# Prompt attention, selected and window branches: the value matmuls' output shape and the per-head normalise, gate and accumulate step on the Vector engine

A Trainium2 kernel in raw Bass, reviewed for correctness before it was run.

## The reference

~~~python
import jax
import jax.numpy as jnp
from jax import lax
import numpy as np
D_MODEL = 1024
BATCH = 1
SEQ = 1024
DEPTH = 1
DEC_BATCH = 8
DEC_SEQ = 4
PAST_LEN = 512
PAGE_SIZE = 128
NSA_HEADS = 8
NSA_KV_HEADS = 2
NSA_GROUP = NSA_HEADS // NSA_KV_HEADS
NSA_HEAD_DIM = 64
NSA_WIDTH = NSA_HEADS * NSA_HEAD_DIM
NSA_KV_WIDTH = NSA_KV_HEADS * NSA_HEAD_DIM
CMP_BLOCK = 32
CMP_STRIDE = 16
CMP_HIDDEN = 2 * NSA_HEAD_DIM
SEL_BLOCK = 64
SEL_TOPN = 16
WINDOW = 512
GLA_HEADS = 4
GLA_KEY_WIDTH = D_MODEL // 2
GLA_VAL_WIDTH = D_MODEL
GLA_DK = GLA_KEY_WIDTH // GLA_HEADS
GLA_DV = GLA_VAL_WIDTH // GLA_HEADS
GLA_GATE_RANK = 16
GLA_GATE_TAU = 16.0
GLA_CHUNK = 32
Q_BLOCK = 128
NORM_EPS = 1e-6
NEG_INF = -1e30
TINY = 1e-30
FORCE_BONUS = 1e4
IN_SIZES = (NSA_WIDTH, 6 * NSA_KV_WIDTH, 3 * NSA_HEADS, NSA_WIDTH, GLA_KEY_WIDTH, GLA_KEY_WIDTH, GLA_VAL_WIDTH, GLA_GATE_RANK, GLA_VAL_WIDTH, 2 * D_MODEL)
D_IN = NSA_WIDTH * 2 + 6 * NSA_KV_WIDTH + 3 * NSA_HEADS + 2 * GLA_KEY_WIDTH + 2 * GLA_VAL_WIDTH + GLA_GATE_RANK + 2 * D_MODEL
kernel_name = 'hybrid_nsa_gla_gated_merge_step'
F32 = jnp.float32
def _split_offsets():
    return tuple(int(o) for o in np.cumsum(np.array(IN_SIZES))[:-1])
def rms_norm(x, g):
    xf = x.astype(F32)
    xf = xf * lax.rsqrt(jnp.mean(xf * xf, axis=-1, keepdims=True) + NORM_EPS)
    return xf.astype(x.dtype) * g
def alibi_slopes():
    h = jnp.arange(1, NSA_HEADS + 1, dtype=F32)
    return jnp.exp2(-8.0 * h / NSA_HEADS).reshape(NSA_KV_HEADS, NSA_GROUP)
def alibi_bias(slopes, dist):
    return -slopes[:, :, None, None] * dist[..., None, None, :, :].astype(F32)
def masked_softmax(s, mask):
    s = jnp.where(mask, s, NEG_INF)
    p = jnp.where(mask, jnp.exp(s - jnp.max(s, axis=-1, keepdims=True)), 0.0)
    return p / jnp.maximum(jnp.sum(p, axis=-1, keepdims=True), TINY)
def attend(q, k, v, bias, mask):
    scale = q.shape[-1] ** -0.5
    s = jnp.einsum('...qgrd,...kgd->...grqk', q.astype(F32), k.astype(F32)) * scale + bias
    p = masked_softmax(s, mask)
    o = jnp.einsum('...grqk,...kgd->...qgrd', p, v.astype(F32))
    return o, p
def compress_blocks(x, pe, w1, w2):
    B, L, G, hd = x.shape
    n_cmp = (L - CMP_BLOCK) // CMP_STRIDE + 1
    idx = np.arange(n_cmp)[:, None] * CMP_STRIDE + np.arange(CMP_BLOCK)[None, :]
    blocks = x[:, idx] + pe[:, None, :]
    flat = blocks.transpose(0, 1, 3, 2, 4).reshape(B, n_cmp, G, CMP_BLOCK * hd)
    return jax.nn.silu(flat @ w1) @ w2
def cmp_block_end(L):
    n_cmp = (L - CMP_BLOCK) // CMP_STRIDE + 1
    return np.arange(n_cmp) * CMP_STRIDE + CMP_BLOCK - 1
def sel_overlap(n_cmp, n_sel):
    cs = np.arange(n_cmp)[:, None] * CMP_STRIDE
    ss = np.arange(n_sel)[None, :] * SEL_BLOCK
    ov = np.clip(np.minimum(cs + CMP_BLOCK, ss + SEL_BLOCK) - np.maximum(cs, ss), 0, None)
    return jnp.asarray((ov / CMP_BLOCK).astype(np.float32))
def to_sel_blocks(x):
    B, L, G, hd = x.shape
    n_sel = -(-L // SEL_BLOCK)
    xp = jnp.pad(x, ((0, 0), (0, n_sel * SEL_BLOCK - L), (0, 0), (0, 0)))
    return xp.reshape(B, n_sel, SEL_BLOCK, G, hd)
def nsa_cmp_slc(q, q_pos, kc, vc, cmp_end, ks_blocks, vs_blocks, slopes):
    B, Tq, G, R, hd = q.shape
    dist_c = q_pos[:, None] - cmp_end[None, :]
    o_cmp, p_cmp = attend(q, kc, vc, alibi_bias(slopes, dist_c), (dist_c >= 0)[None, None])
    n_sel = ks_blocks.shape[1]
    imp = jnp.einsum('bgrqc,cs->bgqs', p_cmp, sel_overlap(kc.shape[1], n_sel))
    blk = np.arange(n_sel)
    valid = blk[None, :] * SEL_BLOCK <= q_pos[:, None]
    forced = (blk[None, :] == 0) | (blk[None, :] == q_pos[:, None] // SEL_BLOCK)
    score = jnp.where(valid, imp + jnp.where(forced, FORCE_BONUS, 0.0), NEG_INF)
    _, idx = lax.top_k(score, min(SEL_TOPN, n_sel))
    n = idx.shape[-1]
    bi = jnp.arange(B)[:, None, None, None]
    gi = jnp.arange(G)[None, :, None, None]
    kg = ks_blocks.transpose(0, 3, 1, 2, 4)[bi, gi, idx].reshape(B, G, Tq, n * SEL_BLOCK, hd)
    vg = vs_blocks.transpose(0, 3, 1, 2, 4)[bi, gi, idx].reshape(B, G, Tq, n * SEL_BLOCK, hd)
    kpos = (idx[..., None] * SEL_BLOCK + jnp.arange(SEL_BLOCK)).reshape(B, G, Tq, n * SEL_BLOCK)
    dist_s = q_pos[None, None, :, None] - kpos
    s = (jnp.einsum('bqgrd,bgqkd->bgrqk', q.astype(F32), kg.astype(F32)) * hd ** -0.5
         - slopes[None, :, :, None, None] * dist_s[:, :, None].astype(F32))
    p = masked_softmax(s, (dist_s >= 0)[:, :, None])
    o_slc = jnp.einsum('bgrqk,bgqkd->bqgrd', p, vg.astype(F32))
    return o_cmp, o_slc
def window_attend(q, k, v, q_pos, k_pos, slopes):
    dist = q_pos[..., :, None] - k_pos[..., None, :]
    mask = (dist >= 0) & (dist < WINDOW) & (k_pos[..., None, :] >= 0)
    o, _ = attend(q, k, v, alibi_bias(slopes, dist), mask[..., None, None, :, :])
    return o
def window_prompt(q, k, v, slopes):
    B, T = k.shape[:2]
    nqb = T // Q_BLOCK
    band = np.arange(nqb)[:, None] * Q_BLOCK + np.arange(WINDOW + Q_BLOCK)[None, :]
    pad = ((0, 0), (WINDOW, 0), (0, 0), (0, 0))
    kb = jnp.pad(k, pad)[:, band]
    vb = jnp.pad(v, pad)[:, band]
    qb = q.reshape(B, nqb, Q_BLOCK, NSA_KV_HEADS, NSA_GROUP, NSA_HEAD_DIM)
    o = window_attend(qb, kb, vb, np.arange(T).reshape(nqb, Q_BLOCK), band - WINDOW, slopes)
    return o.reshape(B, T, NSA_KV_HEADS, NSA_GROUP, NSA_HEAD_DIM)
def gla_chunked(q, k, v, log_a, s0, chunk):
    B, T, H, dk = q.shape
    dv = v.shape[-1]
    n = T // chunk
    def to_chunks(a):
        return a.astype(F32).reshape(B, n, chunk, H, a.shape[-1]).transpose(1, 0, 2, 3, 4)
    qc, kc, vc, gc = to_chunks(q), to_chunks(k), to_chunks(v), to_chunks(log_a)
    b = jnp.cumsum(gc, axis=2)
    b_last = b[:, :, -1:]
    q_dec = qc * jnp.exp(b)
    k_inv = kc * jnp.exp(-b)
    k_tail = kc * jnp.exp(b_last - b)
    causal = np.tril(np.ones((chunk, chunk), dtype=bool))
    a_intra = jnp.where(causal, jnp.einsum('nbihd,nbjhd->nbhij', q_dec, k_inv), 0.0)
    o_intra = jnp.einsum('nbhij,nbjhv->nbihv', a_intra, vc)
    def step(S, xs):
        qd, kt, vv, bl = xs
        o_inter = jnp.einsum('bihd,bhdv->bihv', qd, S)
        S = jnp.exp(bl[:, 0])[..., None] * S + jnp.einsum('bjhd,bjhv->bhdv', kt, vv)
        return S, o_inter
    s_final, o_inter = lax.scan(step, s0.astype(F32), (q_dec, k_tail, vc, b_last))
    o = (o_intra + o_inter).transpose(1, 0, 2, 3, 4).reshape(B, T, H, dv)
    return o, s_final
def mixer_inputs(h, w_in, a_up, a_b):
    B, T, _ = h.shape
    (q, kv, gate, z_a, q_g, k_g, v_g, a_low, z_b, merge) = jnp.split(h @ w_in, _split_offsets(), axis=-1)
    q = q.reshape(B, T, NSA_KV_HEADS, NSA_GROUP, NSA_HEAD_DIM)
    kv = kv.reshape(B, T, 6, NSA_KV_HEADS, NSA_HEAD_DIM)
    gate = jax.nn.sigmoid(gate.astype(F32)).reshape(B, T, 3, NSA_KV_HEADS, NSA_GROUP)
    q_g = q_g.reshape(B, T, GLA_HEADS, GLA_DK) * GLA_DK ** -0.5
    k_g = k_g.reshape(B, T, GLA_HEADS, GLA_DK)
    v_g = v_g.reshape(B, T, GLA_HEADS, GLA_DV)
    log_a = (jax.nn.log_sigmoid((a_low @ a_up + a_b).astype(F32)) / GLA_GATE_TAU).reshape(B, T, GLA_HEADS, GLA_DK)
    return (q, kv[:, :, 0], kv[:, :, 1], kv[:, :, 2], kv[:, :, 3], kv[:, :, 4], kv[:, :, 5],
            gate, z_a, q_g, k_g, v_g, log_a, z_b, merge)
def mixer_outputs(x, o_cmp, o_slc, o_win, gate, z_a, o_gla, z_b, merge, gla_g, w_ba, w_bb, w_out):
    B, T, _ = x.shape
    o_nsa = gate[:, :, 0, :, :, None] * o_cmp + gate[:, :, 1, :, :, None] * o_slc + gate[:, :, 2, :, :, None] * o_win
    o_nsa = o_nsa.reshape(B, T, NSA_WIDTH).astype(x.dtype) * jax.nn.silu(z_a)
    o_g = o_gla * lax.rsqrt(jnp.mean(o_gla * o_gla, axis=-1, keepdims=True) + NORM_EPS)
    o_g = (o_g.astype(x.dtype) * gla_g).reshape(B, T, GLA_VAL_WIDTH) * jax.nn.silu(z_b)
    g_a, g_b = jnp.split(merge, 2, axis=-1)
    mix = jax.nn.sigmoid(g_a) * (o_nsa @ w_ba) + jax.nn.sigmoid(g_b) * (o_g @ w_bb)
    return x + mix @ w_out
def prompt_layer(x, lp, slopes):
    (g_norm, w_in, pk_pe, pk_w1, pk_w2, pv_pe, pv_w1, pv_w2, a_up, a_b, gla_g, w_ba, w_bb, w_out) = lp
    B, T, _ = x.shape
    h = rms_norm(x, g_norm)
    (q, k_cmp, v_cmp, k_slc, v_slc, k_win, v_win, gate, z_a, q_g, k_g, v_g, log_a, z_b, merge) = mixer_inputs(h, w_in, a_up, a_b)
    kc = compress_blocks(k_cmp, pk_pe, pk_w1, pk_w2)
    vc = compress_blocks(v_cmp, pv_pe, pv_w1, pv_w2)
    cmp_end = cmp_block_end(T)
    ks_blocks = to_sel_blocks(k_slc)
    vs_blocks = to_sel_blocks(v_slc)
    nqb = T // Q_BLOCK
    qb = q.reshape(B, nqb, Q_BLOCK, NSA_KV_HEADS, NSA_GROUP, NSA_HEAD_DIM).swapaxes(0, 1)
    posb = jnp.arange(T, dtype=jnp.int32).reshape(nqb, Q_BLOCK)
    def block_fn(args):
        qq, pp = args
        return nsa_cmp_slc(qq, pp, kc, vc, cmp_end, ks_blocks, vs_blocks, slopes)
    o_cmp, o_slc = lax.map(block_fn, (qb, posb))
    o_cmp = o_cmp.swapaxes(0, 1).reshape(B, T, NSA_KV_HEADS, NSA_GROUP, NSA_HEAD_DIM)
    o_slc = o_slc.swapaxes(0, 1).reshape(B, T, NSA_KV_HEADS, NSA_GROUP, NSA_HEAD_DIM)
    o_win = window_prompt(q, k_win, v_win, slopes)
    s0 = jnp.zeros((B, GLA_HEADS, GLA_DK, GLA_DV), F32)
    o_gla, s_gla = gla_chunked(q_g, k_g, v_g, log_a, s0, GLA_CHUNK)
    y = mixer_outputs(x, o_cmp, o_slc, o_win, gate, z_a, o_gla, z_b, merge, gla_g, w_ba, w_bb, w_out)
    keep = min(WINDOW, T)
    return y, (k_cmp, v_cmp, k_slc, v_slc, k_win[:, T - keep:], v_win[:, T - keep:], s_gla)
def gather_pages(pool, page_table):
    rows = pool[page_table]
    return rows.reshape(page_table.shape[0], page_table.shape[1] * pool.shape[1], pool.shape[2], pool.shape[3])
def sample_layer(x, lp, slopes, pk_cmp, pv_cmp, pk_slc, pv_slc, buf_k, buf_v, s_prev, page_table):
    (g_norm, w_in, pk_pe, pk_w1, pk_w2, pv_pe, pv_w1, pv_w2, a_up, a_b, gla_g, w_ba, w_bb, w_out) = lp
    DB, DS, _ = x.shape
    past = page_table.shape[1] * pk_cmp.shape[1]
    h = rms_norm(x, g_norm)
    (q, k_cmp, v_cmp, k_slc, v_slc, k_win, v_win, gate, z_a, q_g, k_g, v_g, log_a, z_b, merge) = mixer_inputs(h, w_in, a_up, a_b)
    q_pos = past + np.arange(DS)
    kc_all = jnp.concatenate([gather_pages(pk_cmp, page_table), k_cmp], axis=1)
    vc_all = jnp.concatenate([gather_pages(pv_cmp, page_table), v_cmp], axis=1)
    L = past + DS
    kc = compress_blocks(kc_all, pk_pe, pk_w1, pk_w2)
    vc = compress_blocks(vc_all, pv_pe, pv_w1, pv_w2)
    ks_blocks = to_sel_blocks(jnp.concatenate([gather_pages(pk_slc, page_table), k_slc], axis=1))
    vs_blocks = to_sel_blocks(jnp.concatenate([gather_pages(pv_slc, page_table), v_slc], axis=1))
    o_cmp, o_slc = nsa_cmp_slc(q, q_pos, kc, vc, cmp_block_end(L), ks_blocks, vs_blocks, slopes)
    w_buf = buf_k.shape[1]
    keys_w = jnp.concatenate([buf_k, k_win], axis=1)
    vals_w = jnp.concatenate([buf_v, v_win], axis=1)
    k_pos = past - w_buf + np.arange(w_buf + DS)
    o_win = window_attend(q, keys_w, vals_w, q_pos, k_pos, slopes)
    o_gla, s_gla = gla_chunked(q_g, k_g, v_g, log_a, s_prev, DS)
    y = mixer_outputs(x, o_cmp, o_slc, o_win, gate, z_a, o_gla, z_b, merge, gla_g, w_ba, w_bb, w_out)
    return y, (k_cmp, v_cmp, k_slc, v_slc, keys_w[:, DS:], vals_w[:, DS:], s_gla)
def setup_inputs(seed: int = 0) -> dict:
    key = jax.random.key(seed)
    ks = jax.random.split(key, 32)
    n_pages = PAST_LEN // PAGE_SIZE
    n_used = DEC_BATCH * n_pages
    n_pool = n_used + n_used // 4
    w_buf = min(WINDOW, PAST_LEN)
    G, hd = NSA_KV_HEADS, NSA_HEAD_DIM
    def nrm(k, shape, scale):
        return scale * jax.random.normal(k, shape, F32)
    pool_shape = (DEPTH, n_pool, PAGE_SIZE, G, hd)
    page_table = jax.random.permutation(ks[0], n_pool)[:n_used].reshape(DEC_BATCH, n_pages).astype(jnp.int32)
    return {
        'x_prompt': nrm(ks[1], (BATCH, SEQ, D_MODEL), 1.0),
        'x_sample': nrm(ks[2], (DEC_BATCH, DEC_SEQ, D_MODEL), 1.0),
        'cache_k_cmp': nrm(ks[3], pool_shape, 1.0),
        'cache_v_cmp': nrm(ks[4], pool_shape, 1.0),
        'cache_k_slc': nrm(ks[5], pool_shape, 1.0),
        'cache_v_slc': nrm(ks[6], pool_shape, 1.0),
        'cache_k_win': nrm(ks[7], (DEPTH, DEC_BATCH, w_buf, G, hd), 1.0),
        'cache_v_win': nrm(ks[8], (DEPTH, DEC_BATCH, w_buf, G, hd), 1.0),
        'state_gla': nrm(ks[9], (DEPTH, DEC_BATCH, GLA_HEADS, GLA_DK, GLA_DV), 1.0),
        'page_table': page_table,
        'norm_g': 1.0 + nrm(ks[10], (DEPTH, D_MODEL), 0.1),
        'w_in': nrm(ks[11], (DEPTH, D_MODEL, D_IN), D_MODEL ** -0.5),
        'phi_k_pe': nrm(ks[12], (DEPTH, CMP_BLOCK, hd), 0.1),
        'phi_k_w1': nrm(ks[13], (DEPTH, CMP_BLOCK * hd, CMP_HIDDEN), (CMP_BLOCK * hd) ** -0.5),
        'phi_k_w2': nrm(ks[14], (DEPTH, CMP_HIDDEN, hd), CMP_HIDDEN ** -0.5),
        'phi_v_pe': nrm(ks[15], (DEPTH, CMP_BLOCK, hd), 0.1),
        'phi_v_w1': nrm(ks[16], (DEPTH, CMP_BLOCK * hd, CMP_HIDDEN), (CMP_BLOCK * hd) ** -0.5),
        'phi_v_w2': nrm(ks[17], (DEPTH, CMP_HIDDEN, hd), CMP_HIDDEN ** -0.5),
        'gla_alpha_up': nrm(ks[18], (DEPTH, GLA_GATE_RANK, GLA_KEY_WIDTH), GLA_GATE_RANK ** -0.5),
        'gla_alpha_b': nrm(ks[19], (DEPTH, GLA_KEY_WIDTH), 0.1),
        'gla_norm_g': 1.0 + nrm(ks[20], (DEPTH, GLA_DV), 0.1),
        'w_branch_a': nrm(ks[21], (DEPTH, NSA_WIDTH, D_MODEL), NSA_WIDTH ** -0.5),
        'w_branch_b': nrm(ks[22], (DEPTH, GLA_VAL_WIDTH, D_MODEL), GLA_VAL_WIDTH ** -0.5),
        'w_out': nrm(ks[23], (DEPTH, D_MODEL, D_MODEL), D_MODEL ** -0.5),
        'final_norm_g': 1.0 + nrm(ks[24], (D_MODEL,), 0.1),
    }
def reference(x_prompt, x_sample, cache_k_cmp, cache_v_cmp, cache_k_slc, cache_v_slc, cache_k_win, cache_v_win,
              state_gla, page_table, norm_g, w_in, phi_k_pe, phi_k_w1, phi_k_w2, phi_v_pe, phi_v_w1, phi_v_w2,
              gla_alpha_up, gla_alpha_b, gla_norm_g, w_branch_a, w_branch_b, w_out, final_norm_g):
    slopes = alibi_slopes()
    y_p, y_s = x_prompt, x_sample
    prompt_new, sample_new = [], []
    for l in range(DEPTH):
        lp = (norm_g[l], w_in[l], phi_k_pe[l], phi_k_w1[l], phi_k_w2[l], phi_v_pe[l], phi_v_w1[l], phi_v_w2[l],
              gla_alpha_up[l], gla_alpha_b[l], gla_norm_g[l], w_branch_a[l], w_branch_b[l], w_out[l])
        y_p, st_p = prompt_layer(y_p, lp, slopes)
        y_s, st_s = sample_layer(y_s, lp, slopes, cache_k_cmp[l], cache_v_cmp[l], cache_k_slc[l], cache_v_slc[l],
                                 cache_k_win[l], cache_v_win[l], state_gla[l], page_table)
        prompt_new.append(st_p)
        sample_new.append(st_s)
    y_prompt = rms_norm(y_p, final_norm_g)
    y_sample = rms_norm(y_s, final_norm_g)
    (p_k_cmp, p_v_cmp, p_k_slc, p_v_slc, p_k_win, p_v_win, p_gla) = [jnp.stack(t) for t in zip(*prompt_new)]
    (s_k_cmp, s_v_cmp, s_k_slc, s_v_slc, s_k_win, s_v_win, s_gla) = [jnp.stack(t) for t in zip(*sample_new)]
    return (y_prompt, y_sample, p_k_cmp, p_v_cmp, p_k_slc, p_v_slc, p_k_win, p_v_win, p_gla,
            s_k_cmp, s_v_cmp, s_k_slc, s_v_slc, s_k_win, s_v_win, s_gla)
_drawn_inputs = setup_inputs
def setup_inputs(seed=0):
    import zlib
    import numpy as np
    out = dict(_drawn_inputs(seed))
    spreads = {}
    factors = {'cache_k_cmp': 4.797,
     'phi_k_pe': 8.0,
     'phi_k_w1': 4.198,
     'phi_k_w2': 4.131,
     'phi_v_pe': 6.509}
    for name, (base, spread) in spreads.items():
        noise = np.random.default_rng([zlib.crc32(name.encode()), seed]).standard_normal(out[name].shape)
        drawn = base * np.exp(spread * noise) if base else spread * noise
        out[name] = jnp.asarray(drawn.astype(out[name].dtype))
    for name, factor in factors.items():
        out[name] = (out[name] * factor).astype(out[name].dtype)
    return out
~~~

## The kernel before

This version passed the check below.

Parts that the change does not touch are left out, as marked.

~~~python
from contextlib import ExitStack
import concourse.bass as bass
from concourse import mybir
F32 = mybir.dt.float32
I32 = mybir.dt.int32
ALU = mybir.AluOpType
ACT = mybir.ActivationFunctionType
AX = mybir.AxisListType.X
P = 128
D = 1024
KT = D // P
SEQ = 1024
PT = SEQ // P
DB, DS = 8, 4
ST = DB * DS
TILES = PT + 1
TOK = SEQ + ST
NF = TOK // 3
PAST, PAGE, NPAGES, NPOOL = 512, 128, 4, 40
H, G, R, HD = 8, 2, 4, 64
CB, CS, SB_POS = 32, 16, 32
NCP = (SEQ - CB) // CS + 1
NCS = (PAST + DS - CB) // CS + 1
WIN = 512
GH, DK, DV = 4, 128, 256
RANK, TAU = 16, 16.0
CH = 32
EPS, BIG, TINY = 1e-6, 1e30, 1e-30
NSLOT = 4
C_Q, C_KV, C_GATE, C_ZA = 0, 512, 1280, 1304
C_QG, C_KG, C_VG, C_AL, C_ZB, C_MRG = 1816, 2328, 2840, 3864, 3880, 4904
def rows_of(t):
    return P if t < PT else ST
def hybrid_step(nc, a, outs):
# ... lines 35 to 39 left out
    def sem(name):
        if name not in sem_names:
            sem_names[name] = ctx.enter_context(nc.semaphore(name))
        return sem_names[name]
    def sb(stack, name, shape, dt=F32):
        return stack.enter_context(nc.sbuf_tensor(name, shape, dt))
    with ctx:
# ... lines 47 to 54 left out
        ps = ctx.enter_context(nc.psum_tensor("ps", [P, 8, 512], F32))
        o_spill = nc.dram_tensor("o_spill", [P, TILES, 512], F32, kind="Internal").ap()
        gate_spill = nc.dram_tensor("gate_spill", [DB, H, DS, 3], F32, kind="Internal").ap()
        orow_spill = nc.dram_tensor("orow_spill", [DB, H, DS, HD], F32, kind="Internal").ap()
# ... lines 59 to 141 left out
        def banks(set_, m=P):
            return ps[0:m, 3 * set_:3 * set_ + 3, 0:NF]
        def split3(ap):
            return ap.rearrange("p (n c) -> p n c", n=3)
        nsa = ExitStack()
# ... lines 147 to 155 left out
        NK = PAST + ST
# ... lines 157 to 162 left out
        NB = 4
        pgs = ExitStack()
        NPG = 6
# ... lines 166 to 178 left out
        NFT = 9
        with nc.Block() as block:
# ... lines 181 to 244 left out
            def _(pool):
# ... lines 246 to 256 left out
                pool.dma_start(pt_all, a["page_table"].rearrange("b g -> (b g)").unsqueeze(0)
                               .to_broadcast([P, DB * NPAGES])).then_inc(sem("table"), 16)
                for m in (ident, tri):
                    pool.memset(m[:, :], 0.0 if m is ident else 1.0).then_inc(sem("consts0"), 1)
# ... lines 261 to 290 left out
            def _(dve):
# ... lines 292 to 295 left out
                dve.wait_ge(sem("sd_ready"), 1)
                nc.vector.reciprocal(rstd, ssq).then_inc(sem("rstd_ready"), 1)
                dve.wait_ge(sem("vectors"), 16 * 7)
                for t in range(TILES):
# ... lines 300 to 309 left out
                for q in range(NPAGES):
                    rr = slice(32 * q, 32 * q + 32)
                    link(nc.vector.tensor_scalar(
                        idx[rr, :], pt_all[rr, :].rearrange("p (b g) -> p b g", g=NPAGES)[:, :, q],
                        32, None, ALU.mult))
                    ins = nc.vector.tensor_tensor(idx[rr, :], idx[rr, :], pbase[rr, :].to_broadcast([32, DB]),
                                                  ALU.add)
                    link(ins)
                dve.sem_inc(sem("idx_ready"), 1)
                dve.wait_ge(sem("z_iota"), 1)
                link(nc.vector.tensor_scalar(hi, pi, 3, None, ALU.bitwise_and))
                link(nc.vector.tensor_copy(t_row, hi))
                link(nc.vector.tensor_scalar(hi, pi, 5, None, ALU.logical_shift_right))
                link(nc.vector.tensor_copy(b_row, hi))
                link(nc.vector.tensor_scalar(hi, pi, 2, 7, ALU.logical_shift_right, ALU.bitwise_and))
                link(nc.vector.tensor_copy(hf, hi))
                link(nc.vector.tensor_scalar(m0, hf, float(R), None, ALU.is_lt))
                link(nc.vector.tensor_scalar(m1, hf, float(R), None, ALU.is_ge))
                link(nc.vector.tensor_scalar(hi, hi, -1, 126, ALU.mult, ALU.add))
                link(nc.vector.tensor_scalar(si, hi, 23, None, ALU.logical_shift_left))
                link(nc.vector.tensor_copy(sl_row, zcol[:, 2:3]))
                link(nc.vector.tensor_scalar(zcb[:, :], zcb[:, :], t_row, sl_row, ALU.add, ALU.mult))
                link(nc.vector.tensor_scalar(zx[:, :], zx[:, :], t_row, None, ALU.add))
                new = slice(PAST, NK)
                for gp in range(2):
                    for br in range(2):
                        zb = zbias[:, gp, br, :]
                        link(nc.vector.tensor_scalar(zb, zx[:, :], sl_row, None, ALU.mult))
                        link(nc.vector.tensor_scalar(zm[:, new], zx[:, new], 0.0, BIG, ALU.is_lt, ALU.mult))
                        link(nc.vector.tensor_tensor(zb[:, new], zb[:, new], zm[:, new], ALU.add))
                        link(nc.vector.tensor_scalar(zm[:, new], bcols, float(-NB * gp), b_row, ALU.add, ALU.not_equal))
                        link(nc.vector.tensor_scalar(zm[:, new], zm[:, new], BIG, None, ALU.mult))
                        link(nc.vector.tensor_tensor(zb[:, new], zb[:, new], zm[:, new], ALU.add))
                        if br == 1:
                            link(nc.vector.tensor_scalar(zm[:, :], zx[:, :], float(WIN), BIG, ALU.is_ge, ALU.mult))
                            link(nc.vector.tensor_tensor(zb, zb, zm[:, :], ALU.add))
                for t in range(TILES):
                    n = rows_of(t)
# ... lines 348 to 350 left out
            def _(act):
# ... lines 352 to 372 left out
                for t in range(TILES):
                    n = rows_of(t)
                    act.wait_ge(sem("v_done"), t + 1)
                    nc.scalar.activation(vtok[0:n, t, :], ps[0:n, 6 + t % 2, 0:256], ACT.Copy)\
                        .then_inc(sem("v_copied"), 1)
                act.wait_ge(sem("f_done"), NFT)
                nc.scalar.activation(split3(gaT[:, :]), banks(0, 48), ACT.Copy).then_inc(sem("f_copied"), 1)
                act.wait_ge(sem("gate_done"), 1)
                nc.scalar.activation(gate[:, 0:PT, :], ps[:, 3, 0:24 * PT].rearrange("p (t c) -> p t c", c=24),
                                     ACT.Sigmoid).then_inc(sem("gate_ready"), 1)
                nc.scalar.activation(gate[0:ST, PT, :], ps[0:ST, 3, 24 * PT:24 * PT + 24],
                                     ACT.Sigmoid).then_inc(sem("gate_ready"), 1)
            @block.sync
            def _(sp):
# ... lines 387 to 395 left out
                for j, (pd, sd) in enumerate(((p_vs, s_vs), (p_vw, s_vw))):
                    t0 = 0 if j == 0 else PT - WIN // P
                    store(sp, pd[0, 0].rearrange("(t p) g d -> p t (g d)", p=P), vtok[:, t0:PT, P * j:P * j + P])
                    if j == 0:
                        store(sp, sd[0].rearrange("b s g d -> (b s) (g d)"), vtok[0:ST, PT, 0:P])
                    else:
                        for b in range(DB):
                            store(sp, sd[0, b, WIN - DS:WIN].rearrange("s g d -> s (g d)"),
                                  vtok[DS * b:DS * b + DS, PT, P:2 * P])
                sp.wait_ge(sem("ktok_copied"), TILES)
                for j, (pd, sd) in enumerate(((p_kc, s_kc), (p_vc, s_vc), (p_ks, s_ks), (p_kw, s_kw))):
# ... lines 407 to 415 left out
                for b in range(DB):
                    sp.dma_start(gate_spill[b].rearrange("x t c -> t c x"),
                                 gate[DS * b:DS * b + DS, PT, :].rearrange("t (c x) -> t c x", c=3),
                                 allow_slow_non_contiguous=True).then_inc(sem("gate_spilled"), 16)
                sp.wait_ge(sem("stored"), 16 * out_count[0])
# ... lines 421 to 428 left out
        STEPS = 4
# ... lines 430 to 432 left out
        with nc.Block() as block:
# ... lines 434 to 562 left out
            def _(act):
                copy = lambda dst, src: nc.scalar.activation(dst, src, ACT.Copy)
                prompt, batches = regroup(copy, 1, "act")
                def activations(st):
# ... lines 567 to 595 left out
        pP = sb(s3, "pP", [P, 2, 1024])
        pPT = sb(s3, "pPT", [P, 2, 1024])
        bias = sb(s3, "bias", [P, 2, 1024 + 640])
        ndist = sb(s3, "ndist", [P, 1024])
        cdist = sb(s3, "cdist", [P, 2, 512])
        stat = sb(s3, "stat", [P, 256])
        tmp = sb(s3, "tmp", [P, 2, 512])
        cP = pP[:, :, 512:1024]
        mcol = stat[:, 0:16]
        wcol = stat[:, 32:48]
        def lcol(h):
            return stat[:, 64 + 16 * (h % 2):80 + 16 * (h % 2)]
        mcmp = (stat[:, 96:104], stat[:, 48:56])
# ... lines 609 to 611 left out
        U = units()
        def keys_range(i, br):
            k0 = 0 if br == 0 else max(0, i - WIN // P)
            return k0, i + 1 - k0
        parts, nparts = [], 0
        for h, i, br in U:
            nk = keys_range(i, br)[1]
            cuts = [(0, nk)] if nk <= 4 else [(0, (nk + 1) // 2), ((nk + 1) // 2, nk // 2)]
            parts.append([(nparts + j, c, w) for j, (c, w) in enumerate(cuts)])
            nparts += len(cuts)
        def copied(m):
            return sem(("pT_act", "pT_dve")[m % 2]), m // 2 + 1
        def copy_part(eng, copy, n, which):
            for m, c, w in parts[n]:
# ... lines 626 to 628 left out
                if n >= 2:
                    eng.wait_ge(sem("av_done"), n - 1)
                copy(pPT[:, n % 2, P * c:P * (c + w)], ps[:, 4 + m % 2, 0:P * w])\
                    .then_inc(sem(("pT_act", "pT_dve")[which]), 1)
        with nc.Block() as block:
            @block.tensor
            def _(pe):
# ... lines 636 to 653 left out
                def cmp_values(i):
                    pe.wait_ge(sem("cmp_pT"), 2 * i + 2)
                    if i >= 2:
                        pe.wait_ge(sem("cmp_out"), i - 1)
                    for h in range(H):
                        mm = nc.tensor.matmul(ps[:, 6 + i % 2, HD * h:HD * h + HD], pPT[0:64, i % 2, P * h:P * h + P],
                                              vc[:, HD * (h // R):HD * (h // R) + HD], start=True, stop=True)
                    mm.then_inc(sem("cmp_av"), 1)
                cmp_scores(0)
                cmp_scores(1)
                for i in range(PT + 1):
                    if i < PT:
                        cmp_turn(i)
                    if i + 2 < PT:
                        cmp_scores(i + 2)
                    if i >= 1:
                        cmp_values(i - 1)
                pe.wait_ge(sem("cmp_out"), PT)
                def scores(n):
                    h, i, br = U[n]
                    g, r = h // R, h % R
                    k0, nk = keys_range(i, br)
                    if n >= 2:
                        pe.wait_ge(sem("scored"), n - 1)
                    for c in range(0, nk, 4):
                        w = min(4, nk - c) * P
                        mm = nc.tensor.matmul(ps[:, 2 * (n % 2) + c // 4, 0:w],
                                              qT[HD * g:HD * g + HD, r, P * i:P * i + P],
                                              kT[HD * g:HD * g + HD, 2 + br, P * (k0 + c):P * (k0 + c) + w],
                                              start=True, stop=True)
                    mm.then_inc(sem("qk_done"), 1)
                def transposes(n):
                    pe.wait_ge(sem("probs"), n + 1)
                    for m, c, w in parts[n]:
                        if m >= 2:
                            pe.wait_ge(*copied(m - 2))
                        for k in range(w):
                            mm = nc.tensor.transpose(ps[:, 4 + m % 2, P * k:P * k + P],
                                                     pP[:, n % 2, P * (c + k):P * (c + k) + P], ident[:, :])
                        mm.then_inc(sem("pT_ready"), 1)
                def values(n):
                    h, i, br = U[n]
                    g = h // R
                    k0, nk = keys_range(i, br)
                    for m, c, w in parts[n]:
                        pe.wait_ge(*copied(m))
                    if i == 0 and h >= 1:
                        pe.wait_ge(sem("head_out"), 2 * (h - 1) + br + 1)
                    for k in range(nk):
                        mm = nc.tensor.matmul(ps[:, 6 + br, HD * i:HD * i + HD], pPT[:, n % 2, P * k:P * k + P],
                                              vtok[:, k0 + k, P * br + HD * g:P * br + HD * g + HD],
                                              start=(k == 0), stop=(k == nk - 1))
                    mm.then_inc(sem("av_done"), 1)
                scores(0)
                scores(1)
                for n in range(len(U) + 1):
                    if n < len(U):
                        transposes(n)
                    if n >= 1:
                        values(n - 1)
                    if n + 2 < len(U):
                        scores(n + 2)
            @block.gpsimd
            def _(pool):
                link = linker(pool, "pool_link")
                pool.wait_ge(sem("slopes"), H)
                for i in range(PT):
                    if i >= 2:
                        pool.wait_ge(sem("cmp_scored"), i - 1)
                    v = cdist[:, i % 2, :].rearrange("p (h c) -> p h c", h=H)
                    link(nc.gpsimd.iota(v, pattern=[[0, H], [-CS, 64]], base=P * i - (CB - 1), channel_multiplier=1,
                                        allow_small_or_imprecise_dtypes=True))
                    link(nc.gpsimd.tensor_tensor(v, v, slope[:, :].unsqueeze(2).to_broadcast([P, H, 64]), ALU.mult))
                    nc.gpsimd.affine_select(out=v, in_=v, compare_op=ALU.is_ge, fill=BIG, base=P * i - (CB - 1),
                                            pattern=[[0, H], [-CS, 64]], channel_multiplier=1)\
                        .then_inc(sem("cbias"), 1)
                link(nc.gpsimd.iota(ndist[:, :], pattern=[[-1, 1024]], base=896, channel_multiplier=1,
                                    allow_small_or_imprecise_dtypes=True))
                for h in range(H):
                    if h >= 2:
                        pool.wait_ge(sem("scored"), 16 * (h - 1))
                    bs, bw = bias[:, h % 2, 0:1024], bias[:, h % 2, 1024:1664]
                    link(nc.gpsimd.tensor_scalar(bs, ndist[:, :], 2.0 ** -(h + 1), None, ALU.mult))
                    link(nc.gpsimd.affine_select(out=bs, in_=bs, compare_op=ALU.is_ge, fill=BIG, base=896,
                                                 pattern=[[-1, 1024]], channel_multiplier=1))
                    link(nc.gpsimd.tensor_copy(bw, bs[:, 384:1024]))
                    nc.gpsimd.affine_select(out=bw[:, 0:P], in_=bw[:, 0:P], compare_op=ALU.is_gt, fill=BIG, base=0,
                                            pattern=[[1, P]], channel_multiplier=-1).then_inc(sem("bias_ready"), 1)
            @block.vector
            def _(dve):
                link = linker(dve, "dve_link")
                v8 = lambda ap: ap.rearrange("p (h c) -> p h c", h=H)
                wide = lambda ap: ap.unsqueeze(2).to_broadcast([P, H, 64])
                def cmp_score(i):
                    dve.wait_ge(sem("cmp_qk"), i + 1)
                    dve.wait_ge(sem("cbias"), i + 1)
                    if i >= 2:
                        dve.wait_ge(sem("cmp_exp"), i - 1)
                    t = sS[:, i % 2, 0:512]
                    nc.vector.tensor_tensor(t.rearrange("p (g c) -> p g c", g=G),
                                            ps[:, 2 * (i % 2):2 * (i % 2) + 2, 0:256],
                                            cdist[:, i % 2, :].rearrange("p (g c) -> p g c", g=G), ALU.add)\
                        .then_inc(sem("cmp_scored"), 1)
                    dve.wait_ge(sem("cmp_scored"), i + 1)
                    m = mcmp[i % 2]
                    if i >= 2:
                        dve.wait_ge(sem("cmp_sub"), i - 1)
                    link(nc.vector.tensor_reduce(m, v8(t), AX, ALU.min))
                    nc.vector.tensor_tensor(v8(sS[:, i % 2, 512:1024]), v8(t), wide(m), ALU.subtract)\
                        .then_inc(sem("cmp_sub"), 1)
                def cmp_weights(i):
                    e = pP[:, i % 2, 0:512]
                    dve.wait_ge(sem("cmp_exp"), i + 1)
                    if P * i < CB - 1:
                        link(nc.vector.scalar_tensor_tensor(out=e, in0=sS[:, i % 2, 0:512], scalar=0.5 * BIG, in1=e,
                                                            op0=ALU.is_lt, op1=ALU.mult))
                    l = lcmp[i % 2]
                    if i >= 2:
                        dve.wait_ge(sem("cmp_probs"), i - 1)
                    link(nc.vector.tensor_reduce(l, v8(e), AX, ALU.add))
                    link(nc.vector.tensor_scalar(l, l, TINY, None, ALU.max))
                    link(nc.vector.reciprocal(l, l))
                    link(nc.vector.tensor_tensor(l, l, gate[:, i, 0:8], ALU.mult))
                    if i >= 2:
                        dve.wait_ge(sem("cmp_T"), 2 * (i - 1))
                    nc.vector.tensor_tensor(v8(cP[:, i % 2, :]), v8(e), wide(l), ALU.mult)\
                        .then_inc(sem("cmp_probs"), 1)
                cmp_score(0)
                for i in range(PT):
                    if i + 1 < PT:
                        cmp_score(i + 1)
                    cmp_weights(i)
                dve.wait_ge(sem("cmp_out"), PT)
                def score(n):
                    h, i, br = U[n]
                    k0, nk = keys_range(i, br)
                    dve.wait_ge(sem("qk_done"), n + 1)
                    dve.wait_ge(sem("bias_ready"), h + 1)
                    if n >= 2:
                        dve.wait_ge(sem("probs"), n - 1)
                    w = nk * P
                    b0 = (1024 if br == 0 else 1664) - w
                    nc.vector.tensor_tensor_reduce(
                        sS[:, n % 2, 0:w], ps[:, 2 * (n % 2):2 * (n % 2) + 2, :].rearrange("p a c -> p (a c)")[:, 0:w],
                        bias[:, h % 2, b0:b0 + w], 1.0, 3e38, ALU.add, ALU.min,
                        mcol[:, 2 * i + br:2 * i + br + 1]).then_inc(sem("scored"), 1)
                def finish(h, br):
                    dve.wait_ge(sem("av_done"), 16 * h + 15 + br)
                    pick = lambda ap: ap.rearrange("p (i b) -> p i b", b=2)[:, :, br]
                    link(nc.vector.tensor_scalar(pick(wcol), pick(lcol(h)), TINY, None, ALU.max))
                    link(nc.vector.reciprocal(pick(wcol), pick(wcol)))
                    link(nc.vector.tensor_tensor(pick(wcol), pick(wcol), gate[:, 0:PT, 8 * (1 + br) + h], ALU.mult))
                    nc.vector.tensor_tensor(v8(tmp[:, br, :]), ps[:, 6 + br, :].rearrange("p (h c) -> p h c", h=PT),
                                            pick(wcol).unsqueeze(2).to_broadcast([P, PT, HD]), ALU.mult)\
                        .then_inc(sem("head_out"), 1)
                    dve.wait_ge(sem("head_out"), 2 * h + br + 1)
                    o = o_acc[:, 0:PT, HD * h:HD * h + HD]
                    link(nc.vector.tensor_tensor(o, o, v8(tmp[:, br, :]), ALU.add))
                score(0)
                score(1)
                for n in range(len(U) + 1):
                    if n < len(U):
                        copy_part(dve, nc.vector.tensor_copy, n, 1)
                    if n >= 1 and n % 16 == 0:
                        finish(n // 16 - 1, 0)
                        finish(n // 16 - 1, 1)
                    if n + 2 < len(U):
                        score(n + 2)
            @block.scalar
            def _(act):
                def cmp_copies(i):
                    for j in range(2):
                        act.wait_ge(sem("cmp_T"), 2 * i + j + 1)
                        if i >= 2:
                            act.wait_ge(sem("cmp_av"), i - 1)
                        nc.scalar.activation(pPT[0:64, i % 2, 512 * j:512 * j + 512], ps[0:64, 4 + j, :], ACT.Copy)\
                            .then_inc(sem("cmp_pT"), 1)
                for i in range(PT + 1):
                    if i < PT:
                        act.wait_ge(sem("cmp_sub"), i + 1)
                        if i >= 2:
                            act.wait_ge(sem("cmp_probs"), i - 1)
                        nc.scalar.activation(pP[:, i % 2, 0:512], sS[:, i % 2, 512:1024], ACT.Exp, scale=-1.0)\
                            .then_inc(sem("cmp_exp"), 1)
                    if i >= 1:
                        cmp_copies(i - 1)
                    if i >= 2:
                        act.wait_ge(sem("cmp_av"), i - 1)
                        nc.scalar.activation(o_acc[:, i - 2, :], ps[:, 6 + i % 2, :], ACT.Copy)\
                            .then_inc(sem("cmp_out"), 1)
                act.wait_ge(sem("cmp_av"), PT)
                nc.scalar.activation(o_acc[:, PT - 1, :], ps[:, 6 + (PT - 1) % 2, :], ACT.Copy).then_inc(sem("cmp_out"), 1)
                def probs(n):
                    h, i, br = U[n]
                    w = keys_range(i, br)[1] * P
                    act.wait_ge(sem("scored"), n + 1)
                    if n >= 2:
                        act.wait_ge(sem("pT_ready"), parts[n - 2][-1][0] + 1)
                    if h >= 2 and i == 0:
                        act.wait_ge(sem("head_out"), 2 * (h - 1))
                    c = 2 * i + br
                    nc.scalar.activation(pP[:, n % 2, 0:w], sS[:, n % 2, 0:w], ACT.Exp, bias=mcol[:, c:c + 1],
                                         scale=-1.0, accum_out=lcol(h)[:, c:c + 1]).then_inc(sem("probs"), 1)
                copy = lambda dst, src: nc.scalar.activation(dst, src, ACT.Copy)
                probs(0)
                for n in range(len(U)):
                    if n + 1 < len(U):
                        probs(n + 1)
                    copy_part(act, copy, n, 0)
        s3.close()
        s4 = ExitStack()
# ... lines 865 to 874 left out
        ZU = [(gp, br) for gp in range(2) for br in range(3)]
        PU = [(gp, br) for gp, br in ZU if br < 2]
        with nc.Block() as block:
            @block.tensor
            def _(pe):
                u2 = 0
                pe.wait_ge(sem("Qb_ready"), G * R)
                for u, (gp, br) in enumerate(ZU):
                    nk = NCS if br == 2 else NK
                    if br < 2:
                        pe.wait_ge(sem(f"kp_loaded{u2 % 2}"), 16 * NB * (u2 // 2 + 1))
# ... lines 886 to 920 left out
                    for b in range(NB):
# ... lines 922 to 925 left out
                        else:
# ... lines 927 to 929 left out
                            mm = nc.tensor.matmul(ps[rows, 6, 0:P], zPT[0:ST, 4, rows],
                                                  vtok[0:ST, PT, P * br:P * br + P], start=False, stop=True)
                    mm.then_inc(sem("z_av"), 1)
                    if br < 2:
                        u2 += 1
            @block.gpsimd
            def _(pool):
                link = linker(pool, "pool_link")
                def fetch(n):
                    gp, br = PU[n]
                    for dst, name, slc, win in ((kp, "kp", a["cache_k_slc"], a["cache_k_win"]),
                                                (vp, "vp", a["cache_v_slc"], a["cache_v_win"])):
                        for b in range(NB):
                            B = NB * gp + b
                            if br == 0:
                                ins = pool.indirect_dma_start(
                                    dst[:, n % 2, b, :], None, slc.rearrange("o n (s j) g d -> (o n s) (j g d)", j=4),
                                    bass.IndirectOffsetOnAxis(ap=idx[:, B:B + 1], axis=0))
                            else:
                                ins = pool.dma_start(dst[:, n % 2, b, :],
# ... lines 950 to 959 left out
            def _(dve):
# ... lines 961 to 972 left out
                for u, (gp, br) in enumerate(ZU):
                    if br < 2:
# ... lines 975 to 980 left out
                        u2 += 1
                    nk = NCS if br == 2 else NK
                    dve.wait_ge(sem("z_qk"), u + 1)
                    if u >= 1:
                        dve.wait_ge(sem("z_probs"), u)
                    nc.vector.tensor_tensor_reduce(
                        zS[:, 0:nk], ps[:, 0:2, :].rearrange("p a c -> p (a c)")[:, 0:nk],
                        zcb[:, :] if br == 2 else zbias[:, gp, br, :], 1.0, 3e38, ALU.add, ALU.min, zmin)\
                        .then_inc(sem("z_scored"), 1)
                    dve.wait_ge(sem("zPT_done"), u + 1)
# ... lines 991 to 994 left out
                    else:
                        link(nc.vector.tensor_copy(zPT[:, 0:4, :].rearrange("p j c -> p (j c)"), ps[:, 2, :]))
                        nc.vector.tensor_copy(zPT[0:ST, 4, :], ps[0:ST, 3, 0:P]).then_inc(sem("zPT_copied"), 1)
                    link(nc.vector.tensor_scalar(w0, zsum, TINY, None, ALU.max))
                    link(nc.vector.reciprocal(w0, w0))
                    gcol = (1, 2, 0)[br]
                    link(nc.vector.tensor_tensor(w0, w0, grow[:, gp, gcol:gcol + 1], ALU.mult))
# ... lines 1002 to 1004 left out
                    link(nc.vector.scalar_tensor_tensor(out=orow[:, gp, :], in0=ps[:, 6, 0:HD], scalar=w0,
                                                        in1=orow[:, gp, :], op0=ALU.mult, op1=ALU.add))
                    nc.vector.scalar_tensor_tensor(out=orow[:, gp, :], in0=ps[:, 6, HD:P], scalar=w1,
                                                   in1=orow[:, gp, :], op0=ALU.mult, op1=ALU.add)\
                        .then_inc(sem("z_out"), 1)
                    dve.wait_ge(sem("z_out"), u + 1)
            @block.scalar
            def _(act):
                for u, (gp, br) in enumerate(ZU):
                    nk = NCS if br == 2 else NK
                    act.wait_ge(sem("z_scored"), u + 1)
                    if u >= 1:
                        act.wait_ge(sem("zPT_done"), u)
                        act.wait_ge(sem("z_out"), u)
                    nc.scalar.activation(zP[:, 0:nk], zS[:, 0:nk], ACT.Exp, bias=zmin, scale=-1.0,
                                         accum_out=zsum).then_inc(sem("z_probs"), 1)
            @block.sync
# ... lines 1022 to 1040 left out
        NCH = SEQ // CH
# ... lines 1042 to 1051 left out
        S = sb(s5, "S", [P, 2, DV])
# ... lines 1053 to 1062 left out
        AT = e1[:, 0:SEQ]
# ... lines 1064 to 1066 left out
        NP_ = 3
        ncore = PT + 1
        with nc.Block() as block:
            @block.tensor
            def _(pe):
                def project(h):
# ... lines 1073 to 1076 left out
                    w = slot(name)
                    for f, lhs in enumerate((lambda k: (w[:, k, 0:P], h_cols(k)), lambda k: (w[:, k, P:2 * P], h_cols(k)))):
                        feature_major(f % 2, lhs, KT).then_inc(sem("g_done"), 1)
                    released[number[name]] = (sem("g_done"), 3 * h + 2)
# ... lines 1081 to 1097 left out
                def core(h, last):
                    pe.wait_ge(sem("elem_done"), h + 1)
                    pe.wait_ge(sem("raw_copied"), 3 * min(h + 2, GH))
                    pe.wait_ge(sem("gv_copied"), TILES * min(h + 2, GH))
                    for t in range(PT):
                        for c in range(4):
# ... lines 1104 to 1156 left out
            def _(pool):
                link = linker(pool, "pool_link")
                pool.dma_start(aup[32:48, :], a["gla_alpha_up"][0]).then_inc(sem("aup_loaded"), 16)
                for m in (reset, bmr, bmt, Wk):
                    f = m[tuple([slice(None)] * len(m.shape))]
                    nc.gpsimd.memset(f, 0.0 if m is Wk else 1.0).then_inc(sem("g_ones"), 1)
                nc.gpsimd.tensor_copy(tris[:, :], tri[0:ST, 0:ST]).then_inc(sem("g_ones"), 1)
# ... lines 1164 to 1166 left out
                link(nc.gpsimd.memset(reset[:, SEQ:TOK:DS], 0.0))
                keep = lambda out, base, pattern, cm: link(nc.gpsimd.affine_select(
                    out=out, in_=out, compare_op=ALU.is_ge, fill=0.0, base=base, pattern=pattern, channel_multiplier=cm))
                keep(bmr[:, :, :], 0, [[-DS, DB], [1, ST]], 0)
# ... lines 1171 to 1176 left out
            def _(dve):
                link = linker(dve, "dve_link")
                chunks_of = lambda ap: ap[:, 0:SEQ].rearrange("p (n i) -> p n i", i=CH)
                seqs_of = lambda ap: ap[:, SEQ:TOK].rearrange("p (b t) -> p b t", t=DS)
                tt = nc.vector.tensor_tensor
                def elementwise(h):
# ... lines 1183 to 1185 left out
                    q, k, z = raw[:, 0, :], raw[:, 1, :], raw[:, 2, :]
                    nc.vector.scalar_tensor_tensor(out=e1[:, :], in0=z, scalar=-1.0, in1=z, op0=ALU.mult, op1=ALU.min)\
                        .then_inc(sem("to_act"), 1)
                    dve.wait_ge(sem("from_act"), 4 * h + 1)
                    link(nc.vector.scalar_tensor_tensor(out=eb[:, :], in0=z, scalar=0.0, in1=e1[:, :],
                                                        op0=ALU.min, op1=ALU.subtract))
                    nc.vector.tensor_tensor_scan(bsum[:, :], reset[:, :], eb[:, :], 0.0, ALU.mult, ALU.add)\
                        .then_inc(sem("to_act"), 1)
                    dve.wait_ge(sem("to_act"), 3 * h + 2)
# ... lines 1195 to 1199 left out
                    link(tt(kis[:, :], k[:, SEQ:TOK], e1[:, SEQ:TOK], ALU.mult))
                    link(tt(chunks_of(e1), chunks_of(bsum)[:, :, CH - 1:CH].to_broadcast([P, NCH, CH]), chunks_of(bsum),
                            ALU.subtract))
                    tt(seqs_of(e1), seqs_of(bsum)[:, :, DS - 1:DS].to_broadcast([P, DB, DS]), seqs_of(bsum),
                       ALU.subtract).then_inc(sem("to_act"), 1)
                    dve.wait_ge(sem("from_act"), 4 * h + 4)
                    link(tt(kt[:, :], k, e1[:, :], ALU.mult))
                    kc4 = kt[:, 0:SEQ].rearrange("p (t c i) -> p t c i", t=PT, c=4)
                    for c in range(1, 5):
                        dst = Wk[:, :, c, :] if c < 4 else W4[:, :, :]
                        if c > 1:
                            w = CH * (c - 1)
                            link(tt(dst[:, :, 0:w], Wk[:, :, c - 1, 0:w],
                                    ebt[:, :, c - 1, CH - 1:CH].to_broadcast([P, PT, w]), ALU.mult))
                        link(nc.vector.tensor_copy(dst[:, :, CH * (c - 1):CH * c], kc4[:, :, c - 1, :]))
                        link(tt(dec[:, :, c:c + 1], dec[:, :, c - 1:c], ebt[:, :, c - 1, CH - 1:CH], ALU.mult))
# ... lines 1216 to 1224 left out
                def core(h):
                    for j in range(2):
                        dve.wait_ge(sem("at_done"), 2 * h + j + 1)
                        tt(AT[:, 512 * j:512 * j + 512].rearrange("p (t i) -> p t i", t=4),
                           ps[:, j, :].rearrange("p (t i) -> p t i", t=4),
                           tri[:, :].unsqueeze(1).to_broadcast([P, 4, P]), ALU.mult).then_inc(sem("at_copied"), 1)
                    for t in range(PT):
                        c = PT * h + t
# ... lines 1233 to 1341 left out
        NZ = 12
        with nc.Block() as block:
# ... lines 1344 to 1375 left out
            def _(dve):
# ... lines 1377 to 1382 left out
                NG = GH * PT
# ... lines 1384 to 1498 left out
        with nc.Block() as block:
# ... lines 1500 to 1513 left out
            def _(dve):
                link = linker(dve, "dve_link")
                dve.wait_ge(sem("fg_loaded"), 16)
                for t in range(TILES):
# ... lines 1518 to 1523 left out
                    nc.vector.tensor_tensor(y, ps[0:n, 2 * (t % 4):2 * (t % 4) + 2, :].rearrange("p a c -> p (a c)"),
                                            xr[0:n, t % 3, :], ALU.add).then_inc(sem("y_added"), 1)
                    ss, r = fst[0:n, 2 * t:2 * t + 1], fst[0:n, 2 * t + 1:2 * t + 2]
                    dve.wait_ge(sem("y_squared"), t + 1)
                    nc.vector.tensor_scalar(r, ss, 1.0 / D, EPS, ALU.mult, ALU.add).then_inc(sem("y_var"), 1)
                    dve.wait_ge(sem("y_sd"), t + 1)
                    link(nc.vector.reciprocal(r, ss))
# ... lines 1531 to 1545 left out
            def _(sp):
                sp.dma_start(fg[:, :], a["final_norm_g"].unsqueeze(0).to_broadcast([P, D])).then_inc(sem("fg_loaded"), 16)
                def load_x(t):
                    src = a["x_prompt"][0, P * t:P * t + P, :] if t < PT else \
# ... lines 1550 to 1565 left out
_INS = ["x_prompt", "x_sample", "cache_k_cmp", "cache_v_cmp", "cache_k_slc", "cache_v_slc", "cache_k_win",
# ... lines 1567 to 1569 left out
_OUTS = ([(1, SEQ, D), (DB, DS, D)] + [(1, 1, SEQ, G, HD)] * 4 + [(1, 1, WIN, G, HD)] * 2 + [(1, 1, GH, DK, DV)]
         + [(1, DB, DS, G, HD)] * 4 + [(1, DB, WIN, G, HD)] * 2 + [(1, DB, GH, DK, DV)])
def kernel(**inputs):
# ... lines 1573 to 1578 left out
    for name in _INS:
        x = _np.ascontiguousarray(inputs[name])
        arrays[f"in_{name}"] = x
        args[name] = nc.dram_tensor(f"in_{name}", x.shape, _mybir.dt.from_np(x.dtype), kind="ExternalInput").ap()
    outs = [nc.dram_tensor(f"out_{i}", shape, F32, kind="ExternalOutput").ap() for i, shape in enumerate(_OUTS)]
# ... lines 1584 to 1587 left out
~~~

## The change

The value matmul of each query tile but the last now streams its 64 value columns twice through a zero-stride view. It fills its own column slot of the PSUM bank and the next slot, and the next tile then overwrites that next slot. The per-head finish is merged over both branches: one clamp, one reciprocal and one gate multiply act on all 16 denominators. The two scaled products and the two additions into `o_acc` follow. This gives fewer small Vector instructions per head, and the denominators are prepared before the value matmuls have finished.

~~~diff
--- before.py
+++ after.py
@@ -698,12 +698,15 @@
                     for m, c, w in parts[n]:
                         pe.wait_ge(*copied(m))
                     if i == 0 and h >= 1:
                         pe.wait_ge(sem("head_out"), 2 * (h - 1) + br + 1)
+                    copies = min(2, PT - i)
                     for k in range(nk):
-                        mm = nc.tensor.matmul(ps[:, 6 + br, HD * i:HD * i + HD], pPT[:, n % 2, P * k:P * k + P],
-                                              vtok[:, k0 + k, P * br + HD * g:P * br + HD * g + HD],
-                                              start=(k == 0), stop=(k == nk - 1))
+                        v = vtok[:, k0 + k, P * br + HD * g:P * br + HD * g + HD].unsqueeze(1)
+                        mm = nc.tensor.matmul(
+                            ps[:, 6 + br, HD * i:HD * (i + copies)].rearrange("p (x d) -> p x d", x=copies),
+                            pPT[:, n % 2, P * k:P * k + P], v.to_broadcast([P, copies, HD]),
+                            start=(k == 0), stop=(k == nk - 1))
                     mm.then_inc(sem("av_done"), 1)
                 scores(0)
                 scores(1)
                 for n in range(len(U) + 1):
@@ -796,28 +799,29 @@
                     nc.vector.tensor_tensor_reduce(
                         sS[:, n % 2, 0:w], ps[:, 2 * (n % 2):2 * (n % 2) + 2, :].rearrange("p a c -> p (a c)")[:, 0:w],
                         bias[:, h % 2, b0:b0 + w], 1.0, 3e38, ALU.add, ALU.min,
                         mcol[:, 2 * i + br:2 * i + br + 1]).then_inc(sem("scored"), 1)
-                def finish(h, br):
-                    dve.wait_ge(sem("av_done"), 16 * h + 15 + br)
-                    pick = lambda ap: ap.rearrange("p (i b) -> p i b", b=2)[:, :, br]
-                    link(nc.vector.tensor_scalar(pick(wcol), pick(lcol(h)), TINY, None, ALU.max))
-                    link(nc.vector.reciprocal(pick(wcol), pick(wcol)))
-                    link(nc.vector.tensor_tensor(pick(wcol), pick(wcol), gate[:, 0:PT, 8 * (1 + br) + h], ALU.mult))
-                    nc.vector.tensor_tensor(v8(tmp[:, br, :]), ps[:, 6 + br, :].rearrange("p (h c) -> p h c", h=PT),
-                                            pick(wcol).unsqueeze(2).to_broadcast([P, PT, HD]), ALU.mult)\
-                        .then_inc(sem("head_out"), 1)
-                    dve.wait_ge(sem("head_out"), 2 * h + br + 1)
+                def finish(h):
+                    dve.wait_ge(sem("probs"), 16 * h + 16)
+                    w = wcol.rearrange("p (i b) -> p b i", b=2)
+                    link(nc.vector.tensor_scalar(wcol, lcol(h), TINY, None, ALU.max))
+                    link(nc.vector.reciprocal(wcol, wcol))
+                    link(nc.vector.tensor_tensor(w, w, gate[:, 0:PT, 8 + h:24:8].rearrange("p i b -> p b i"), ALU.mult))
+                    for br in range(2):
+                        dve.wait_ge(sem("av_done"), 16 * h + 15 + br)
+                        nc.vector.tensor_tensor(v8(tmp[:, br, :]), v8(ps[:, 6 + br, :]), wide(w[:, br, :]), ALU.mult)\
+                            .then_inc(sem("head_out"), 1)
                     o = o_acc[:, 0:PT, HD * h:HD * h + HD]
-                    link(nc.vector.tensor_tensor(o, o, v8(tmp[:, br, :]), ALU.add))
+                    for br in range(2):
+                        dve.wait_ge(sem("head_out"), 2 * h + br + 1)
+                        link(nc.vector.tensor_tensor(o, o, v8(tmp[:, br, :]), ALU.add))
                 score(0)
                 score(1)
                 for n in range(len(U) + 1):
                     if n < len(U):
                         copy_part(dve, nc.vector.tensor_copy, n, 1)
                     if n >= 1 and n % 16 == 0:
-                        finish(n // 16 - 1, 0)
-                        finish(n // 16 - 1, 1)
+                        finish(n // 16 - 1)
                     if n + 2 < len(U):
                         score(n + 2)
             @block.scalar
             def _(act):
~~~

## The check

The check is the build for the chip, then a run in the instruction-level simulator with its race detector on. The run must end, and the outputs must be finite and agree with the reference within bounds. The ways it can end:

A. it passes
B. a data race: two accesses to the same memory (SBUF, PSUM or DRAM) that nothing orders, a PSUM bank conflict among them
C. a semaphore race: a wait that different increments can meet, or an increment or clear that is not ordered with a wait and can change what the wait sees
D. deadlock or hang: instructions wait on each other for ever, whether the build finds the cycle, the simulator stops, or the run times out
E. NaN or inf turns up in an output or on the way
F. wrong values: finite, but they differ from the reference by more than the check allows
G. a read of memory that was never written or still holds another tile's data, or an access out of bounds
H. the build refuses the kernel: no space, an operand or instruction that the hardware rules do not allow, or a check of the builder such as low-precision accumulation
I. the chip stops the program with an error

## The review, before the run

**Least trusted place: the second slot written by `values`.** Tile i writes `HD * i:HD * (i + copies)` in bank `6 + br`, with `copies = min(2, PT - i)`. Tile 0 covers columns 0–127, tile 6 covers 384–511, and tile 7 has one copy in 448–511. Nothing leaves the 512-column bank. Slot i+1 holds a duplicate until tile i+1 replaces it, so the result is right only if i rises within each branch.

The body of `units()` is not shown. The guard `if i == 0 and h >= 1` needs tile 0 first. The wait `16 * h + 15 + br` puts each branch's last unit at positions 14 and 15. Both fit the plain order h, i, br.

**Accumulation bits.** By the Trainium skill's PSUM page, a starting matmul clears the written bits of its whole bank on the quadrants it touches, but not the data. Each tile's group is contiguous within its bank. `start=(k == 0)` overwrites both slots and later k add to both. The next tile's start clears the bits and overwrites slot i+1, while finished slots keep their data. No group is open in the bank at that moment. All these writes are in order on the Tensor engine.

**PSUM reuse across heads.** Vector reads bank 6 after `av_done` 16h+15 and bank 7 after 16h+16. The next head's tile 0 writes slots 0 and 1 after `head_out` reaches 2(h-1)+br+1. The increments still come branch 0 then branch 1, two per head, so those values still mean the same reads. Tile 1 follows tile 0 on the same engine.

**Denominators.** `finish` waits for `probs` at 16h+16, which means all 16 `accum_out` columns of `lcol(h)` are written. For h=7 this is 128, equal to `len(U)`. The same columns are next written by head h+2, behind `head_out` at 2(h+1). Both increments of head h follow the linked read. Head h+1 uses the other 16 columns.

**wcol and tmp.** The three `wcol` operations are linked. The two products write separate halves of `tmp`, and each addition waits for 2h+br+1. Before finish returns, both products have completed and both additions are linked. The next head may therefore overwrite `wcol` and `tmp`. The additions into `o` are ordered by `link`.

**Semaphores.** Two `head_out` increments can now be pending before Vector waits. Both come from one in-order engine, as `scored` already does after `score(0)` and `score(1)`. `probs` has a single incrementing engine here.

**Deadlock.** `finish(h)` still sits at n=16h+16, after the `copy_part` call. The Tensor engine reaches values(16h+15) after transposes(16h+16). Those need probs 16h+17, whose score was issued at Vector trip 16h+14. The `head_out` wait comes one Tensor trip later, in values(16h+16), after transposes(16h+17). The score for that unit was issued at Vector trip 16h+15. No new cycle appears, and the new `probs` wait is already implied by reaching `av_done` 16h+16.

**Shapes.** `w` is [128, 2, 8] with element 2i+br, matching `c = 2 * i + br`. The slice `8 + h:24:8` gives columns 8+h and 16+h for every h from 0 to 7, the old `8 * (1 + br) + h`. The length is not an exact multiple of the step for h>0, which is a small indexing risk. `v8` and `wide` use H=8, equal to PT. The moving view [128, copies, 64] matches the output, and 128 columns fit one bank. A zero-stride moving operand is a small build risk.

**Numerics.** Clamp, reciprocal, gate, product and addition order are unchanged. Every `wcol` element is written before use, and no new uninitialised read appears.

Chances: A 89%, B 2%, C 1%, D 1%, E 0.5%, F 2.5%, G 0.5%, H 3%, I 0.5%.

Forecast: A

## The result

The version passed the check.

## Which parts matter

Each of these was run through the same check:

- the change without its part at lines 702 to 705 (from `for k in range(nk):`) of the kernel before: passed the check

## Why

The version passed, and so did the run with the original value matmuls put back beside the merged finish. That second run shows that the merged `finish(h)` holds without the doubled output. The reverse pairing, doubled matmuls with the old per-branch finish, was not run.

**Second slot of the bank.** Tile i writes `HD * i:HD * (i + copies)`, and the duplicate lands in slot i+1. Tile i+1 then writes that slot with `start=(k == 0)`, which overwrites it. Tile 6 ends at column 511, and `copies = min(2, PT - i)` gives tile 7 a single copy in 448–511. Without the `min`, tile 7 would ask for 448–575 of a 512-column bank (not run).

This also needs i to rise within each branch. If tile i came after tile i+1, it would replace a finished slot with the wrong tile's product. The body of `units()` is left out, but finite, correct outputs fit the rising order.

**Reuse of banks 6 and 7 by the next head.** Tile 0 now writes slots 0 and 1, and it still sits behind `pe.wait_ge(sem("head_out"), 2 * (h - 1) + br + 1)`. The increments come from the two products in branch order, so 2h+1 means that bank 6 of head h has been read and 2h+2 means bank 7. If the products ran in the opposite order, tile 0 could overwrite bank 6 while it was still needed (not run).

**Denominators.** The clamp now covers all 16 columns of `lcol(h)` before either `av_done` wait in `finish`. `dve.wait_ge(sem("probs"), 16 * h + 16)` orders it directly after the last `accum_out` of the head. A target of 16h+15 would state no order for the last branch-1 column. For heads 0 to 6, `score(16h+17)` in Vector trip 16h+15 already waits for `probs` at 16h+16. For the last head, lines left out of `copy_part` might supply the order, so whether the slip would fail is open (not run). Head h+2 rewrites these columns behind `head_out` at 2(h+1), and both increments of head h follow the linked clamp.

**`tmp`, `wcol` and `o_acc`.** Both products are issued before either addition, into separate halves of `tmp`. Each addition waits for `2 * h + br + 1`, and the additions are ordered by `link`. By the end of `finish`, both products have completed and both additions are linked, so the next head may rewrite `wcol` and `tmp`. Without the `head_out` waits, nothing would order the branch-0 addition after its product. The Trainium skill's VectorE page says that program order on that engine does not make a read after a write safe.

**Waits across engines.** For heads 0 to 6, trip 16h+16 on Vector runs `finish(h)`, then `score(16h+18)`; for h=7 only `finish` is left on Vector and only values(127) on Tensor. On Tensor, trip 16h+16 runs transposes(16h+16), then values(16h+15), which gives the `av_done` count that `finish` needs. The transposes need the probabilities of unit 16h+16, whose score Vector issued in trip 16h+14. The Tensor wait on `head_out` comes in trip 16h+17, so the wait runs one way only.

**Indices.** `wcol.rearrange("p (i b) -> p b i", b=2)` matches the column `c = 2 * i + br`. `8 + h:24:8` selects 8+h and 16+h for every h from 0 to 7, the two columns that the old code picked one at a time.

The evidence does not settle whether the duplicate slot gains any time, or what any slip marked "not run" would report.

## On a chip

By the Trainium skill's PSUM page, a starting matmul clears the written bits of its whole bank but not the data, measured on trn2, and different banks may be accessed at once; the finished slots, and the overlap of Tensor writes in bank 6 with Vector reads of bank 7, rest on this. Nothing shown covers a run of the zero-stride moving operand on a chip, or measures what streaming 128 columns in place of 64 costs this kernel.

## The review in hindsight

The forecast was right. The deciding step was to list, for each tile, which columns it writes and who overwrites the duplicate, and then to check that `head_out` keeps its meaning when both products are issued before either wait. The deadlock count, with values(16h+15) in Tensor trip 16h+16 and the `head_out` wait one trip later, closed the most likely hang.

The review held back 3% for a build refusal, over the strided gate slice and the zero-stride moving operand. The pass shows that the build took both. The run with the value matmuls restored agrees with its treatment of `finish` as sound in itself. It rightly left the order of `units()` as an inference from the `i == 0` guard and the `av_done` count, since the body is left out.

## What to carry to other kernels

When a matmul is widened so that it spills into a neighbour's PSUM slot, list the columns for every trip, including the last, and check that the neighbour's own starting matmul comes after the widened group's last matmul and that the guard on reuse still precedes the first spill. When two per-branch steps are merged, recount each semaphore: the increments must keep their order, and every read moved ahead of an old wait must still be ordered after its own producer, as the wait on `probs` orders the clamp here. Between a Vector product and the Vector addition that reads it, keep a semaphore wait, since the engine's own order is not enough.
